# A change to a kernel

A Trainium2 kernel in raw Bass. Each change is traced through the code before it is run; then its result is given, and at the end why.

## The inputs

From the reference program:

~~~python
D_MODEL = 1024
BATCH = 1
SEQ = 256
DEPTH = 1
NORM_EPS = 1e-6
N_BRANCHES = 4
BRANCH_WIDTH = 512
D_FF = 4 * D_MODEL
Q_BLOCK = 128
DN_HEADS = 4
DN_HEAD_DIM = 128
DN_CONV = 4
DN_CHUNK = 64
MLA_HEADS = 4
MLA_Q_RANK = 256
MLA_KV_RANK = 128
MLA_NOPE = 128
MLA_ROPE = 64
MLA_V = 128
MLA_QK_DIM = MLA_NOPE + MLA_ROPE
ROPE_THETA = 10000.0
SG_GROUPS = 4
SG_GROUP_DIM = 128
SG_CHUNK = 128
FOX_HEADS = 4
FOX_HEAD_DIM = 128
IN_SPLITS = (
    3 * DN_HEADS * DN_HEAD_DIM,
    DN_HEADS * DN_HEAD_DIM,
    DN_HEADS,
    DN_HEADS,
    MLA_Q_RANK,
    MLA_KV_RANK,
    MLA_ROPE,
    SG_GROUPS * SG_GROUP_DIM,
    SG_GROUPS * SG_GROUP_DIM,
    3 * FOX_HEADS * FOX_HEAD_DIM,
    FOX_HEADS,
    N_BRANCHES * D_MODEL,
)
D_IN = sum(IN_SPLITS)
DEPTH_2 = 2
PLE_DIM = 256
N_EVEN = (DEPTH_2 + 1) // 2
N_ODD = DEPTH_2 // 2
SSD_HEADS = 16
SSD_HEAD_DIM = 64
SSD_INNER = SSD_HEADS * SSD_HEAD_DIM
SSD_GROUPS = 2
SSD_HPG = SSD_HEADS // SSD_GROUPS
SSD_STATE = 128
def setup_inputs(seed=0):
    out = dict(first_inputs(seed))
    for name, value in second_inputs(seed + 1).items():
        if name != "x":
            out[name + "_2"] = value
    return out
def setup_inputs(seed=0):
    import zlib
    import numpy as np
    out = dict(_drawn_inputs(seed))
    spreads = {}
    factors = {'mla_q_norm_g': 5.233,
     'mla_kv_norm_g': 3.37,
     'mla_qk_q_g': 5.053,
     'mla_qk_k_g': 5.242,
     'fox_q_norm_g': 4.035,
     'fox_k_norm_g': 4.323,
     'ssd_conv_b_2': 8.0,
     'ssd_d_2': 47.886,
     'ssd_norm_w_2': 200.0,
     'b_qkv_2': 8.0,
     'attn_sinks_2': 8.0,
     'b_o_2': 5.099,
     'b_ple_gate_2': 8.0,
     'dn_a_log': 32.6,
     'sg_v_norm_g': 3.476,
     'dn_dt_bias': 8.0,
     'dn_out_norm_g': 3.189}
    for name, (base, spread) in spreads.items():
        noise = np.random.default_rng([zlib.crc32(name.encode()), seed]).standard_normal(out[name].shape)
        drawn = base * np.exp(spread * noise) if base else spread * noise
        out[name] = jnp.asarray(drawn.astype(out[name].dtype))
    for name, factor in factors.items():
        out[name] = (out[name] * factor).astype(out[name].dtype)
    return out
~~~

## The kernel

This version passes the check below. Parts that the changes do not touch are left out, as marked.

~~~python
from contextlib import ExitStack
import numpy as np
import concourse.bass as bass
from concourse import mybir
F32 = mybir.dt.float32
F32R = mybir.dt.float32r
I32 = mybir.dt.int32
ACT = mybir.ActivationFunctionType
ALU = mybir.AluOpType
AX_X = mybir.AxisListType.X
P = 128
TOK = 256
NT = TOK // P
D = 1024
KD = D // P
BANK = 512
NEG = -1.0e30
DN_H = 4
DH = 128
W = 512
# ... lines 21 to 24 left out
(O_DN, O_Z, O_A, O_B, O_CQ, O_CKV, O_KR, O_SU, O_SV, O_FOX, O_FF, O_GATE) = (
    [sum(IN_SIZES[:i]) for i in range(len(IN_SIZES))])
ABC = O_SU - O_A
SSD_H, SSD_D, SSD_N, SSD_G = 16, 64, 128, 2
# ... lines 29 to 31 left out
PLE = 256
AH, AKV, AD = 16, 4, 64
# ... lines 34 to 39 stand in the diff
APART = 4
AHEAD = SPLIT - 1
# ... lines 42 to 48 stand in the diff
        g.append((n, "w_in", KD, O_DN + j * W, W, "F"))
    g.append(("abc", "w_in", KD, O_A, ABC + DN_H, "T"))
    g.append(("z", "w_in", KD, O_Z, W, "T"))
# ... lines 52 to 70 left out
    for c in range(2):
        g.append((f"wo{c}", "w_out", KD, c * W, W, "T"))
    for c in range(DFF // W):
        g.append((f"f1_{c}", "w_ff1", KD, c * W, W, "F"))
# ... lines 75 to 84 stand in the diff
    for part, k0 in (("a", KD), ("b", 0)):
        for c in range(2):
            g.append((f"mo{c}{part}", "w_out_mix", KD, c * W, W, "T", k0))
# ... lines 88 to 106 left out
    chunks, units, left = {}, [], [0, 0]
    for n, (name, w, kt, c0, width, mode, *k0) in enumerate(g):
        first, k0 = len(units), k0[0] if k0 else 0
# ... lines 110 to 113 left out
        chunks[name] = (n, first, len(units), kt, width, mode, left[n % 2])
# ... lines 115 to 118 left out
def turn_plan():
    plan, at = {}, 0
# ... lines 121 to 126 left out
def const_table():
    i = np.arange(P)
    same = (i[:, None] // 64) == (i[None, :] // 64)
    parts = {
        "eps6": np.full((P, 1), 1e-6),
        "eps5": np.full((P, 1), 1e-5),
# ... lines 133 to 139 stand in the diff
        "open": np.zeros((P, P)),
        "causal1": np.where(i[None, :] <= i[:, None], 0.0, NEG),
# ... lines 142 to 151 stand in the diff
        at += a.shape[1]
        cols.append(np.asarray(a, np.float32))
    return np.ascontiguousarray(np.concatenate(cols, axis=1))
# ... lines 155 to 161 left out
def starts(table):
    out, at = {}, 0
# ... lines 164 to 167 left out
def build(nc, a, out):
    chunks, units = gemm_plan()
# ... lines 170 to 173 left out
    C = CONST
    ctx = ExitStack()
    with ctx:
# ... lines 177 to 184 left out
        XThi = sb("XThi", [P, KD, TOK], F32R)
        XTlo = sb("XTlo", [P, KD, TOK], F32R)
# ... lines 187 to 194 left out
        logit = sb("logit", [P, NT, 16])
        sp_y = sb("sp_y", [P, NT, 16])
# ... lines 197 to 202 left out
        def con(name):
            at, n = C[name]
            return ct[:, at:at + n]
        ident = con("ident")
# ... lines 207 to 210 left out
        def headv(name):
            at = head_at[name]
            return heads[:, at:at + dict(HEADS)[name]]
# ... lines 214 to 235 left out
        gcs = sb("gcs", [P, 4, 4], where=m1)
# ... lines 237 to 251 left out
        dn = sb("dn", [P, 13, 1024], where=m1a)
# ... lines 253 to 284 left out
        PThi = sb("PThi", [P, 2, TOK], F32R)
        PTlo = sb("PTlo", [P, 2, TOK], F32R)
        dtv = sb("dtv", [P, NT, SSD_H])
        da = sb("da", [P, NT, SSD_H])
        ea2 = sb("ea2", [P, SSD_H])
# ... lines 290 to 305 left out
        zz = sb("zz", [P, NT, D], where=m3)
# ... lines 307 to 338 left out
        scale = dn[:, 9, 0:NT * P].rearrange("p (t s) -> p t s", t=NT)
        d_sq = dn[:, 7:9, :].rearrange("p a b -> p (a b)")
# ... lines 341 to 349 stand in the diff
        pm = ctx.enter_context(nc.psum_tensor("pm", [P, 4, BANK], F32))
        names = """p0_in f_rows x_in x1_in id_in r_in eye c_in k_in w_hi w_lo w_used evac0 evac1 t_pe t_hi t_lo rstd xn cols dn_sq
            dn_l2 dn_rn dn_qkn sp_in sp_e dn_g dn_gc dn_gcs dn_gex dn_rows dn_e0 dn_egr dn_e dn_kk dn_lt dn_kv
# ... lines 353 to 359 stand in the diff
        s_raw = [sem(f"s_raw{i}") for i in range(RAW)]
        evac = (S["evac0"], S["evac1"])
        def evac_at(name):
            return evac[chunks[name][0] % 2], chunks[name][6]
        arrived, per_slot = [], [0] * RAW
        for u, (w, k, nk, c0, width) in enumerate(units):
            per_slot[u % RAW] += len(pieces(c0, width))
            arrived.append(per_slot[u % RAW])
        def landed(name):
            return chunks[name][2]
        def begun(name, n):
            return chunks[name][1] + n
        def branch_tiles(i):
            at = 4 * (0, 0, 1, 1)[i]
            return slice(at, at + 4)
        def accT(name):
            n, _, _, _, w, _, _ = chunks[name]
            return acc[:, n % 2, :, 0:w]
# ... lines 378 to 385 left out
        def heads_tiles(br, st):
            at = branch_tiles((1, 3)[st // 2]).start + 2 * (st % 2)
            return br[:, at:at + 2, :].rearrange("p a b -> p (a b)")
        def score_side(st, i):
            at = 3 * P + 8 * i
# ... lines 391 to 396 stand in the diff
        @block.sync
        def _(sp_):
            sp_.dma_start(X[:, 0, :], a["x"][0:P, :]).then_inc(S["x_in"], 16)
            sp_.dma_start(X[:, 1, :], a["x"][P:2 * P, :]).then_inc(S["x1_in"], 16)
            for u, (w, k, nk, c0, width) in enumerate(units):
# ... lines 402 to 405 left out
                at = 0
                for col, n in pieces(c0, width):
                    src = a[w][k * P:(k + nk) * P, col:col + n].rearrange("(k p) n -> p k n", p=P)
                    sp_.dma_start(raw[:, u % RAW, 0:nk, at:at + n], src).then_inc(s_raw[u % RAW], 16)
# ... lines 410 to 413 left out
            for t in range(NT):
                sp_.wait_ge(S["x_end"], 4 + t)
                sp_.dma_start(rows_out[:, t, W:D], X[:, t, W:D]).then_inc(S["out_done"], 16)
            sp_.wait_ge(S["out_done"], 48)
        @block.gpsimd
        def _(pool):
            for u, (w, k, nk, c0, width) in enumerate(units):
                pool.wait_ge(S["w_hi"], u + 1)
                nc.gpsimd.tensor_tensor(wlo[:, u % SPLIT, 0:nk, 0:width], raw[:, u % RAW, 0:nk, 0:width],
                                        whi[:, u % SPLIT, 0:nk, 0:width].bitcast(F32),
                                        ALU.subtract).then_inc(S["w_lo"], 1)
        @block.scalar
        def _(act):
            seq = [0]
            def link(ins):
                seq[0] += 1
                ins.then_inc(S["act_seq"], 1)
                act.wait_ge(S["act_seq"], seq[0])
            def fn(out_, in_, func, **k):
                return nc.scalar.activation(out_, in_, func, **k)
            def logs():
                nc.scalar.preload_act_table_set("natural_log_exp_and_others")
            split = [0]
            def high_halves(until):
                while split[0] < min(until, len(units)):
                    u = split[0]
                    w, k, nk, c0, width = units[u]
                    act.wait_ge(s_raw[u % RAW], 16 * arrived[u])
                    if u >= SPLIT:
                        act.wait_ge(S["w_used"], u - SPLIT + 1)
                    fn(whi[:, u % SPLIT, 0:nk, 0:width], raw[:, u % RAW, 0:nk, 0:width],
                       ACT.Copy).then_inc(S["w_hi"], 1)
                    split[0] += 1
# ... lines 447 to 449 left out
            def leave(name, out_, func=ACT.Copy):
                ready(name)
                view = accF(name) if chunks[name][5] == "F" else accT(name)
                fn(out_, view, func).then_inc(evac_at(name)[0], 1)
            def turn(name, hi, gain=None, first=0, stop=None):
                g0, n, nf = turns[name]
                for g in range(first, n if stop is None else stop):
                    k = min(2, nf - 2 * g)
                    act.wait_ge(S["t_pe"], g0 + g + 1)
                    bank = pm[:, (g0 + g) % 4, 0:k * TOK].rearrange("p (f t) -> p f t", t=TOK)
                    if gain is None:
                        fn(hi[:, 2 * g:2 * g + k, :], bank, ACT.Copy).then_inc(S["t_hi"], 1)
                    else:
                        for f in range(k):
                            last = fn(hi[:, 2 * g + f, :], bank[:, f, :], ACT.Copy, scale=gain(2 * g + f))
                        last.then_inc(S["t_hi"], 1)
            def turn_tile(name, hi, t):
                g0 = turns[name][0]
                for h in range(2):
                    g = g0 + 2 * t + h
                    act.wait_ge(S["t_pe"], g + 1)
                    bank = pm[:, g % 4, :].rearrange("p (f t) -> p f t", t=P)
# ... lines 472 to 487 left out
            rstd(rs[:, 0:NT], ss[:, 0:NT], D, eps6).then_inc(S["rstd"], 1)
            act.wait_ge(S["cols"], 1)
            fn(colA[:], pm[:, 0, 0:n_a], ACT.Copy)
            fn(colB[:], pm[:, 0, P:P + n_b], ACT.Copy).then_inc(S["cols"], 1)
            act.wait_ge(S["cols"], 2)
# ... lines 493 to 512 left out
            fn(abc[:], accT("abc")[:, :, 0:ABC], ACT.Copy).then_inc(evac_at("abc")[0], 1)
# ... lines 514 to 527 left out
            logs()
            act.wait_ge(S["dn_gcs"], 1)
# ... lines 530 to 536 stand in the diff
            leave("fq", fx[:, :, 0:W])
            high_halves(begun("fk", 3) + AHEAD)
            leave("fk", fx[:, :, W:2 * W])
# ... lines 540 to 553 stand in the diff
            logs()
            fn(rs1[:, 0:16], rs1[:, 0:16], ACT.Exp, scale=-0.5).then_inc(S["f_rn"], 1)
# ... lines 556 to 598 left out
            fn(BRhi[:, branch_tiles(2), :].rearrange("p a b -> p (a b)"),
               pm[:, 0:2, :].rearrange("p a b -> p (a b)"), ACT.Copy).then_inc(S["s_hi"], 1)
# ... lines 601 to 689 left out
            rstd(rs[:, 0:NT], ss[:, 0:NT], D, eps6).then_inc(S["rstd"], 1)
            high_halves(landed("f1_0") + AHEAD)
            act.wait_ge(S["r_row"], 1)
            fn(rb[:], pm[:, 0, 0:TOK], ACT.Copy).then_inc(S["r_rowc"], 1)
            for c in range(DFF // W):
                high_halves(landed(f"f1_{c}") + AHEAD)
                act.wait_ge(S["f1_r"], c + 1)
                if c >= 1:
                    act.wait_ge(S["f1_lo"], c)
                link(fn(f1s[:], f1r[:], ACT.Square))
                fn(FFhi[:, 4 * c:4 * c + 4, :], f1s[:], ACT.Copy).then_inc(S["f1_hi"], 1)
# ... lines 701 to 704 left out
            act.dma_start(pin[:], a["p0"].rearrange("(t p) d -> p t d", p=P)).then_inc(S["p_in"], 16)
            high_halves(landed("f2_1") + AHEAD)
            turn("x3", XThi, first=2)
            high_halves(landed("xbc1") + AHEAD)
# ... lines 709 to 730 stand in the diff
                act.wait_ge(S["b_yd"], b + 1)
                t, cols = b // 2, slice((b % 2) * W, (b % 2 + 1) * W)
                return fn((xe, hst)[t][:, cols], yd[:, t, cols], ACT.Square, accum_out=ss[:, b:b + 1])
            for hb in range(8):
                act.wait_ge(S["b_e0"], hb + 1)
# ... lines 736 to 743 stand in the diff
                if hb in (4, 6):
# ... lines 745 to 748 left out
            for c in range(2):
# ... lines 750 to 752 left out
                fn(BYhi[:, 8 + 4 * c:12 + 4 * c, :], accF(f"sb{c}"), ACT.Copy).then_inc(S["c_hi"], 1)
# ... lines 754 to 764 left out
            def feed_forward(i):
# ... lines 766 to 775 left out
                for c in range(-(-DFF2 // W)):
# ... lines 777 to 783 left out
                    fn(Hhi[:, 4 * c:4 * c + nf, :], fh[:, 0:nf, :], ACT.Copy).then_inc(S["h_hi"], 1)
# ... lines 785 to 861 left out
        def _(v):
            seq = [0]
            V = nc.vector
            def link(ins):
                seq[0] += 1
                ins.then_inc(S["dve_seq"], 1)
                v.wait_ge(S["dve_seq"], seq[0])
            def turn(name, hi, lo, gain=None, first=0, stop=None):
                g0, n, nf = turns[name]
                for g in range(first, n if stop is None else stop):
                    k = min(2, nf - 2 * g)
                    v.wait_ge(S["t_hi"], g0 + g + 1)
                    bank = pm[:, (g0 + g) % 4, 0:k * TOK].rearrange("p (f t) -> p f t", t=TOK)
                    if gain is None:
                        V.tensor_tensor(lo[:, 2 * g:2 * g + k, :], bank, hi[:, 2 * g:2 * g + k, :].bitcast(F32),
                                        ALU.subtract).then_inc(S["t_lo"], 1)
                    else:
                        for f in range(k):
                            last = V.scalar_tensor_tensor(
                                out=lo[:, 2 * g + f, :], in0=bank[:, f, :], scalar=gain(2 * g + f),
                                in1=hi[:, 2 * g + f, :].bitcast(F32), op0=ALU.mult, op1=ALU.subtract)
                        last.then_inc(S["t_lo"], 1)
# ... lines 884 to 911 left out
            def softplus_tail(x, y, n, bank, first=64, step=64):
                at = [bank[:, first + step * i:first + step * i + NT * n].rearrange("p (t h) -> p t h", t=NT) for i in range(3)]
                z, p, o = at[0:3]
                zs_, z2 = (b[:, :, 0:n] for b in (sp_z, sp_z2))
                link(V.tensor_scalar(z, y, 2.0, None, ALU.add))
                link(V.reciprocal(z, z))
                V.tensor_tensor(zs_, z, y, ALU.mult)
                link(V.tensor_tensor(p, z, y, ALU.mult))
                link(V.tensor_tensor(z2, p, zs_, ALU.mult))
                link(V.tensor_scalar(p, z2, 1.0 / 17, 1.0 / 15, ALU.mult, ALU.add))
                link(V.tensor_tensor(p, p, z2, ALU.mult))
                for k in (13, 11, 9, 7, 5, 3):
                    link(V.scalar_tensor_tensor(out=p, in0=p, scalar=1.0 / k, in1=z2, op0=ALU.add, op1=ALU.mult))
                V.tensor_scalar(sp[:, :, 0:n], x, 0.0, None, ALU.max)
                link(V.scalar_tensor_tensor(out=p, in0=p, scalar=1.0, in1=zs_, op0=ALU.add, op1=ALU.mult))
                link(V.scalar_tensor_tensor(out=o, in0=p, scalar=2.0, in1=sp[:, :, 0:n], op0=ALU.mult, op1=ALU.add))
                return o
# ... lines 929 to 948 left out
            for i, turn_at in ((0, 0.25), (1, 0.0)):
# ... lines 950 to 952 left out
                parts = (6.28125, 0.00193500518798828125, 2 * np.pi - 6.28125 - 0.00193500518798828125)
# ... lines 954 to 981 left out
            v.wait_ge(S["w_used"], landed("abc"))
# ... lines 983 to 997 left out
            softplus = softplus_tail(logit[:, :, 0:8], sp_y[:, :, 0:8], 8, free, 0, 16)
# ... lines 999 to 1007 left out
            V.tensor_tensor(kT, pm[:, 2:4, :].rearrange("p a b -> p (a b)"), kT, ALU.mult).then_inc(S["dn_qkn"], 1)
# ... lines 1009 to 1012 left out
            link(V.tensor_copy(gcs[:, 0:2, :], sums[:, 0:2, :]))
            V.tensor_tensor(gcs[:, 2:4, :], sums[:, 2:4, :], gcs[:, 0:2, :], ALU.subtract).then_inc(S["dn_gcs"], 1)
# ... lines 1015 to 1039 stand in the diff
            V.tensor_tensor(ht(d_kbe), kp, heads_of(gex[:, 2]), ALU.mult)
# ... lines 1041 to 1064 stand in the diff
                if s == 2:
                    v.wait_ge(*evac_at("z"))
                    V.tensor_tensor(zs[:].rearrange("p t (k s) -> p t k s", s=P),
# ... lines 1068 to 1076 stand in the diff
            u4 = d_u.rearrange("p (h t s) -> p h t s", h=4, t=NT)
            vn4 = d_vn.rearrange("p (h t s) -> p h t s", h=4, t=NT)
            for n in range(4):
                t, r = n // 2, 64 * (n % 2)
                if n == 0:
                    v.wait_ge(S["dn_uws"], 1)
# ... lines 1083 to 1089 left out
                if n == 0:
                    V.tensor_copy(d_s, pm[:, 3, :]).then_inc(S["sc_s"], 1)
                    v.wait_ge(S["f_rn"], 1)
                    V.tensor_tensor(fx[:, :, 0:D].rearrange("p t (k d) -> p t k d", d=DH),
                                    fx[:, :, 0:D].rearrange("p t (k d) -> p t k d", d=DH),
                                    rs1[:, 0:16].rearrange("p (t k) -> p t k", t=NT).unsqueeze(3)
                                    .to_broadcast([P, NT, 8, DH]), ALU.mult).then_inc(S["f_xn"], 1)
# ... lines 1097 to 1139 left out
            for g in range(4):
                half = pm[:, g // 2, (g % 2) * TOK:(g % 2 + 1) * TOK].rearrange("p (n t) -> p n t", n=NT)
# ... lines 1142 to 1235 left out
            def added(name, c):
                v.wait_ge(S["w_used"], landed(name))
                x = X[:, :, c * W:(c + 1) * W]
                V.tensor_tensor(x, accT(name), x, ALU.add).then_inc(evac_at(name)[0], 1)
# ... lines 1240 to 1248 left out
            for c in range(DFF // W):
                v.wait_ge(S["w_used"], landed(f"f1_{c}"))
                if c >= 1:
                    v.wait_ge(S["f1_hi"], c)
# ... lines 1253 to 1256 left out
                V.engine_nop().then_inc(S["f1_r"], 1)
                v.wait_ge(S["f1_hi"], c + 1)
                V.tensor_tensor(FFlo[:, 4 * c:4 * c + 4, :], f1s[:], FFhi[:, 4 * c:4 * c + 4, :].bitcast(F32),
                                ALU.subtract).then_inc(S["f1_lo"], 1)
# ... lines 1261 to 1268 left out
            for j in range(3):
                v.wait_ge(S["w_used"], landed(f"xbc{j}"))
# ... lines 1271 to 1278 left out
                    if back < 3:
                        link(last)
# ... lines 1281 to 1304 stand in the diff
            v.wait_ge(S["s_cb"], 1)
            V.tensor_tensor(cbm[:], pm[:, 0, :].rearrange("p (k s) -> p k s", s=P),
                            con("tri").unsqueeze(1).to_broadcast([P, 4, P]), ALU.mult)
            v.wait_ge(S["s_ac"], 1)
            sums = pm[:, 2, 0:3 * SSD_H].rearrange("p (k h) -> p k h", k=3)
            link(V.tensor_copy(acs[:, 0:2, :], sums[:, 0:2, :]))
            V.tensor_tensor(acs[:, 2, :], sums[:, 2, :], acs[:, 0, :], ALU.subtract).then_inc(S["s_acc"], 1)
# ... lines 1312 to 1318 left out
            def short_input(c):
                v.wait_ge(S["w_used"], landed(f"sh{c}"))
# ... lines 1321 to 1335 left out
            def short_output(c):
                v.wait_ge(S["w_used"], landed(f"sb{c}"))
# ... lines 1338 to 1359 left out
                                       op0=ALU.min, op1=ALU.mult).then_inc(S["b_m"], 1)
            def finished(b):
# ... lines 1362 to 1368 stand in the diff
            decays(1)
            for hb in range(8):
# ... lines 1371 to 1400 left out
            def normed(n, at, turned, t):
# ... lines 1402 to 1411 left out
                for c in range(2):
                    cols = slice(c * W, (c + 1) * W)
# ... lines 1414 to 1437 left out
            def feed_forward(i):
# ... lines 1439 to 1453 left out
                def gate(part, c, t, whole=True):
                    cols = slice(c * W, (c + 1) * W)
# ... lines 1456 to 1524 left out
        def _(pe):
            T = nc.tensor
            def turn(name, src, first=0, stop=None):
                g0, n, nf = turns[name]
                for g in range(first, n if stop is None else stop):
                    if g0 + g >= 4:
                        pe.wait_ge(S["t_lo"], g0 + g - 3)
                    for f in range(min(2, nf - 2 * g)):
                        for t in range(NT):
                            k = 2 * g + f
                            last = T.transpose(pm[:, (g0 + g) % 4, f * TOK + t * P:f * TOK + (t + 1) * P],
                                               src[:, t, k * P:(k + 1) * P], ident)
                    last.then_inc(S["t_pe"], 1)
# ... lines 1538 to 1563 left out
            def tiles_apart(name, hi, lo, half, between=None, apart=APART):
                n, first, end, kt, width, mode, left = chunks[name]
# ... lines 1566 to 1578 left out
            def product(name, hi, lo, start=0, stop=None, ready=None):
                n, first, end, kt, width, mode, left = chunks[name]
# ... lines 1581 to 1609 left out
            def mm(o, lhs, rhs, start=True, stop=True, **k):
                return T.matmul(o, lhs, rhs, start=start, stop=stop, **k)
            def flat(i, n=P):
                return pm[:, i // BANK, i % BANK:i % BANK + n]
# ... lines 1614 to 1617 left out
            T.transpose(pm[:, 0, P:P + n_b], rowsB[0:n_b, :], ident[0:n_b, 0:n_b]).then_inc(S["cols"], 1)
            pe.wait_ge(S["x1_in"], 16)
            pe.wait_ge(S["cols"], 2)
# ... lines 1621 to 1635 left out
            def from_x(name, start=0, stop=None):
                product(name, XThi, XTlo, start, stop)
# ... lines 1638 to 1649 left out
            mm(pm[:, 0, 20:24], con("tri"), nlf[:, 1, :], start=False).then_inc(S["dn_gc"], 1)
# ... lines 1651 to 1661 left out
            pe.wait_ge(S["dn_e0"], 1)
            pe.wait_ge(S["dn_egr"], 1)
# ... lines 1664 to 1671 stand in the diff
            for i in range(0, 1024, P):
                T.transpose(flat(i), kT[:, i:i + P], ident)
                last = T.transpose(flat(2 * BANK + i), d_v[:, i:i + P], ident)
            last.then_inc(S["dn_kv"], 1)
            from_x("fk", 3, 4)
# ... lines 1677 to 1687 stand in the diff
                for hf in range(2):
                    if s == 1:
# ... lines 1690 to 1712 stand in the diff
            for n in range(4):
                t, r = n // 2, 64 * (n % 2)
                rows = slice(r, r + 64)
                def tile(h):
                    return (h * NT + t) * P
                o_bank = pm[rows, 1 + t, :]
                if n:
# ... lines 1720 to 1725 left out
                    for h in range(4):
                        mm(o_bank[:, h * P:(h + 1) * P], qT[:, tile(h) + r:tile(h) + r + 64],
                           d_s[:, h * P:(h + 1) * P], start=h == 0, stop=False, skip_group_check=True)
# ... lines 1729 to 1735 stand in the diff
                last.then_inc(S["sc_su"], 1)
                from_x(*(("su", 1, 2), ("su", 3, 4), ("gate0_0", 1, 2), ("gate0_0", 3, 4))[n])
# ... lines 1738 to 1743 left out
            def half(name, hi, lo, u, i):
                n, first, _, kt, width, mode, _ = chunks[name]
# ... lines 1746 to 1749 left out
                at, k = (first + u) % SPLIT, UK * u + i
# ... lines 1751 to 1767 left out
                if i == 1:
                    last.then_inc(S["w_used"], 1)
# ... lines 1770 to 1909 left out
            product("xbc0", XThi, XTlo, 1, ready=turned("x3"))
# ... lines 1911 to 1926 stand in the diff
                for g in range(2):
# ... lines 1928 to 1930 left out
            last.then_inc(S["s_cb"], 1)
            for g in range(2):
                last = T.transpose(pm[:, 1, g * P:(g + 1) * P], xbcT[:, 8 + g, 0:P], ident)
            last.then_inc(S["s_bt"], 1)
# ... lines 1935 to 1947 stand in the diff
            last.then_inc(S["s_yo"], 1)
            def rows(hb):
# ... lines 1950 to 1958 left out
            def heads_out(hb):
                b, half = hb // 2, hb % 2
# ... lines 1961 to 1963 left out
                for r in range(4):
                    at = (4 * half + r) * SSD_D
# ... lines 1966 to 1983 stand in the diff
            from_x("sh1")
            from_x("sb1")
# ... lines 1986 to 2019 left out
            pe.wait_ge(S["p_in"], 32)
# ... lines 2021 to 2109 left out
    def flat(name, *shape):
        return np.ascontiguousarray(inputs[name]).reshape(shape)
# ... lines 2112 to 2145 left out
~~~

## The check

Each version is built for the chip and then run in the instruction-level simulator with its race detector on. The run must end, and the outputs must be finite and agree with the reference within bounds. A version can fail by a data race, a semaphore race, a deadlock, NaN or inf, wrong values, a read of memory that it has not written, or a refusal by the build. The simulator fills memory that was never written with NaN and refuses most reads of bytes that still belong to an earlier tile.

## Change 1, to the kernel above

~~~diff
--- before.py
+++ after.py
@@ -34,6 +34,7 @@
 M_XBC, M_DT, M_B = D, D + XBC, D + XBC + SSD_H
 M_C, M_H = M_B + D, M_B + 2 * D
 ALPHA = 4 ** 0.25
+ZA, ZB = 336, 344
 UK = 2
 RAW = 5
 SPLIT = 6
@@ -42,7 +43,11 @@
 PARTIAL = ("mo0a", "mo1a", "ao0a", "ao1a", "ao0b", "ao1b")
 CONTINUED = ("mo0b", "mo1b", "ao0b", "ao1b", "ao0c", "ao1c")
 def pieces(c0, width):
-    return ((c0, ABC), (O_FF, DN_H)) if width == ABC + DN_H else ((c0, width),)
+    if width == ABC + DN_H:
+        return (c0, ABC), (O_FF, DN_H)
+    if width == SSD_H + ZA:
+        return (c0, SSD_H), (0, ZA)
+    return ((c0, width),)
 def gemm_plan():
     g = []
     for j, n in enumerate(("dq", "dk", "dv")):
@@ -75,10 +80,11 @@
     for c in range(2):
         g.append((f"f2_{c}", "w_ff2", DFF // P, c * W, W, "T"))
     for c in range(3):
+        if c == 2:
+            g.append(("dt", "w_in_mix", KD, M_DT, SSD_H + ZA, "T"))
         g.append((f"xbc{c}", "w_in_mix", KD, M_XBC + c * W, W, "F"))
-    g.append(("dt", "w_in_mix", KD, M_DT, SSD_H, "T"))
     for c in range(2):
-        g.append((f"mz{c}", "w_in_mix", KD, c * W, W, "T"))
+        g.append((f"mz{c}", "w_in_mix", KD, ZA + c * ZB, ZB, "T"))
     for c in range(2):
         for n, o in (("sc", M_C), ("sh", M_H), ("sb", M_B)):
             g.append((f"{n}{c}", "w_in_mix", KD, o + c * W, W, "F"))
@@ -133,7 +139,7 @@
         "freq": np.broadcast_to(
             (np.float32(10000.0) ** (-np.arange(0, ROPE, 2, dtype=np.float32) / ROPE))[None], (P, ROPE // 2)),
         "ident": np.eye(P),
-        "tri64": (i[:, None] <= i[None, :]) & same, "strict64": (i[:, None] < i[None, :]) & same,
+        "tri64": (i[:, None] <= i[None, :]) & same,
         "blk64": same, "tri": i[:, None] <= i[None, :], "ones": np.ones((P, P)),
         "strict": i[:, None] < i[None, :],
         "causal0": np.where(i[None, :] <= i[:, None], 0.0, NEG),
@@ -142,10 +148,12 @@
         "prev": np.where(i[None, :] > i[:, None], 0.0, NEG),
         "causal2": np.where(i[None, :] <= i[:, None], 0.0, NEG),
     }
+    r, c = i[:, None] % 64, i[None, :64]
+    parts["tri64c"] = r <= c
+    parts["identc"] = r == c
     for s in range(6):
         h = 1 << s
-        parts[f"lvl{s}"] = ((i[:, None] // (2 * h) == i[None, :] // (2 * h))
-                            & ((i[:, None] // h) % 2 == 0) & ((i[None, :] // h) % 2 == 1))
+        parts[f"lvl{s}"] = (r // (2 * h) == c // (2 * h)) & ((r // h) % 2 == 0) & ((c // h) % 2 == 1)
     at, cols = 0, []
     for n, a in parts.items():
         CONST[n] = (at, a.shape[1])
@@ -341,9 +349,10 @@
         qT, kT = dn[:, 4, :], dn[:, 5, :]
         qT4, kT4, vT4 = (dn[:, 4 + i, :].rearrange("p (h t) -> p h t", h=4) for i in range(3))
         d_v = dn[:, 6, :]
-        d_e, d_lt, d_at, d_egr, d_br = dn[:, 2, :], dn[:, 1, :], dn[:, 3, :], dn[:, 9, :], dn[:, 0, :]
+        d_e, d_lt, d_at, d_br = (dn[:, i, 0:W] for i in (2, 1, 3, 0))
+        d_egr = dn[:, 9, :]
         d_kbe, d_kdec, d_vb = dn[:, 7, :], dn[:, 8, :], dn[:, 0, :]
-        d_x, d_y, d_t1, d_mls = dn[:, 10, :], dn[:, 11, :], dn[:, 12, :], (dn[:, 6, :], dn[:, 2, :])
+        d_x, d_y, d_t1, d_mls = dn[:, 10, 0:W], dn[:, 11, 0:W], dn[:, 12, 0:W], (dn[:, 6, 0:W], dn[:, 2, 0:W])
         d_u, d_w, d_vn, d_s, d_o, d_osq = (
             dn[:, 6, :], dn[:, 12, :], dn[:, 1, :], dn[:, 10, 0:W], dn[:, 5, :], dn[:, 2, :])
         acc = ctx.enter_context(nc.psum_tensor("acc", [P, 2, NT, BANK], F32))
@@ -353,7 +362,7 @@
             dn_vb dn_y1 dn_ml dn_xn dn_zg dn_t1 dn_t1c dn_pq dn_y dn_uw dn_uws sc_ws sc_vn sc_su sc_s dn_osq dn_oss dn_orn dn_o
             m_cn m_cn2 m_in m_sqs m_ss m_rn m_ang m_cs m_rope m_tn m_tnc m_tr m_trc a_sc a_s a_e a_p a_pt a_ptc
             a_o a_hi a_lo f_sq f_ss f_rn f_xn f_t f_tc f_cum f_d s_sq s_ss s_rn s_v s_w s_wt s_mx s_m s_hi s_lo
-            g_done f1_r f1_hi f1_lo silu2 p_in dt_in dt_e dt_g s_cb s_xs s_xsc s_xd s_bt s_btc s_ac
+            g_done f1_r f1_hi f1_lo silu2 p_in dt_in dt_e dt_done s_cb s_xs s_xsc s_xd s_bt s_btc s_ac
             s_acc s_eac s_xe s_st s_stc s_yo s_yod b_row b_e0 b_e b_m b_y b_yd y_z y_ss y_n c_out c_hi c_lo
             ln_in ln_sum ln_rs xh h_x h_hi h_lo a_kd g_x g_s x_end r_row r_rowc t_half q_in act_seq dve_seq fin out_done""".split()
         S = {n: sem(n) for n in names}
@@ -391,6 +400,12 @@
             return pm[:, 2 * (st % 2), at:at + 4].rearrange("p (h j) -> p h j", h=2)
         FILLED = [begun("aq1", 1), begun("aq1", 2), begun("ao0a", 0), begun("ao1a", 0), begun("ao0b", 0),
                   begun("ao1b", 0), begun("ao0c", 0), begun("ao0c", 1)]
+        def diag(j):
+            return slice(64 * j, 64 * j + 64)
+        def own(first, j):
+            return pm[diag(j), first:first + 2, :].rearrange("p a (k s) -> p (a k) s", s=P)[:, :, diag(j)]
+        def by_tile(ap):
+            return ap.rearrange("p (k s) -> p k s", s=64)
         def level_end(s):
             return begun("fv", s + 2) if s < 3 else begun("sv", s - 2)
         block = ctx.enter_context(nc.Block())
@@ -530,7 +545,8 @@
             fn(gex[:, 0:2, :, :], gcs[:].rearrange("p (k t) h -> p k t h", k=2), ACT.Exp).then_inc(S["dn_gex"], 1)
             act.wait_ge(S["dn_rows"], 1)
             act.wait_ge(S["dn_qkn"], 1)
-            fn(d_br, pm[:, 2:4, :].rearrange("p a b -> p (a b)"), ACT.Copy)
+            for j in range(2):
+                fn(by_tile(d_br[diag(j)]), own(2, j), ACT.Copy)
             act.wait_ge(S["dn_e0"], 1)
             fn(d_e, d_e, ACT.Exp).then_inc(S["dn_e"], 1)
             fn(d_egr, pm[:, 0:2, :].rearrange("p a b -> p (a b)"), ACT.Exp).then_inc(S["dn_egr"], 1)
@@ -540,14 +556,15 @@
             for s in range(6):
                 for hf in range(2):
                     act.wait_ge(S["dn_t1"], 2 * s + hf + 1)
-                    fn((d_t1 if s else d_x)[:, hf * W:(hf + 1) * W], pm[:, 2 * hf, :], ACT.Copy).then_inc(S["dn_t1c"], 1)
+                    cols = slice(hf * TOK, (hf + 1) * TOK)
+                    fn((d_t1 if s else d_x)[:, cols], pm[:, 2 * hf, 0:TOK], ACT.Copy).then_inc(S["dn_t1c"], 1)
                 high_halves(level_end(s) + AHEAD)
                 if s == 3:
                     leave("fv", fx[:, :, 2 * W:3 * W])
             fn(merged[:], fx[:, :, 0:D], ACT.Square).then_inc(S["f_sq"], 1)
             act.wait_ge(S["dn_uw"], 1)
             fn(d_u, pm[:, 0:2, :].rearrange("p a b -> p (a b)"), ACT.Copy)
-            fn(d_w, pm[:, 2:4, :].rearrange("p a b -> p (a b)"), ACT.Copy).then_inc(S["dn_uws"], 1)
+            fn(d_w.rearrange("p (k j s) -> p j k s", j=2, s=64), pm[:, 2:4, :].rearrange("p j (k s) -> p j k s", s=64), ACT.Copy).then_inc(S["dn_uws"], 1)
             nc.scalar.preload_act_table_set("natural_log")
             act.wait_ge(S["f_ss"], 1)
             link(fn(rs1[:, 0:16], ss1[:, 0:16], ACT.Ln, scale=1.0 / DH, bias=eps6))
@@ -709,22 +726,28 @@
             def silu2(j):
                 act.wait_ge(*evac_at(f"xbc{j}"))
                 fn(xbcT[:, 4 * j:4 * j + 4, :], xbcT[:, 4 * j:4 * j + 4, :], ACT.Silu).then_inc(S["silu2"], 1)
-            for j in range(3):
-                silu2(j)
-                if j == 0:
-                    turn("p0", PThi)
-                if j < 2:
-                    high_halves(landed(("xbc1", "xbc2")[j]) + AHEAD)
+            silu2(0)
+            turn("p0", PThi)
+            high_halves(landed("xbc1") + AHEAD)
+            silu2(1)
+            high_halves(landed("dt") + AHEAD)
             logs()
             fn(ea2[:], headv("ssd_a_log"), ACT.Exp)
             act.wait_ge(S["dt_in"], 1)
             fn(sp_y[:], sp_y[:], ACT.Exp, scale=-1.0).then_inc(S["dt_e"], 1)
-            high_halves(begun("mz0", 2) + AHEAD)
+            high_halves(begun("xbc2", 2) + AHEAD)
+            act.wait_ge(S["dt_done"], 1)
+            fn(zz[:, :, 0:ZA], accT("dt")[:, :, SSD_H:], ACT.Silu).then_inc(evac_at("dt")[0], 1)
+            high_halves(landed("xbc2") + AHEAD)
+            silu2(2)
+            leave("mz0", zz[:, :, ZA:ZA + ZB], ACT.Silu)
+            logs()
+            high_halves(begun("mz1", 1) + AHEAD)
             act.wait_ge(S["s_bt"], 1)
             fn(bmt[:], pm[:, 1, 0:2 * P], ACT.Copy).then_inc(S["s_btc"], 1)
             act.wait_ge(S["s_acc"], 1)
             fn(eac[:], acs[:, 1:3, :], ACT.Exp).then_inc(S["s_eac"], 1)
-            high_halves(begun("mz1", 1) + AHEAD)
+            high_halves(begun("mz1", 3) + AHEAD)
             act.wait_ge(S["s_st"], 1)
             fn(hst[:], pm[:, 2:4, :].rearrange("p a b -> p (a b)"), ACT.Copy).then_inc(S["s_stc"], 1)
             def squares(b):
@@ -736,8 +759,7 @@
                 row = pm[:, row_bank(hb), :]
                 fn(row, row, ACT.Exp).then_inc(S["b_e"], 1)
                 if hb == 1:
-                    leave("mz0", zz[:, :, 0:W], ACT.Silu)
-                    leave("mz1", zz[:, :, W:D], ACT.Silu)
+                    leave("mz1", zz[:, :, ZA + ZB:D], ACT.Silu)
                     logs()
                 if hb in (1, 4, 7):
                     high_halves(begun("sc0", (1, 4, 7).index(hb)) + AHEAD)
@@ -1015,25 +1037,24 @@
             v.wait_ge(S["dn_rows"], 1)
             for h in range(4):
                 for t in range(NT):
-                    i = (h * NT + t) * P
-                    last = V.scalar_tensor_tensor(out=d_e[:, i:i + P], in0=pm[:, i // BANK, i % BANK:i % BANK + P],
-                                                  scalar=gcs[:, t, h:h + 1], in1=con("strict64"),
-                                                  op0=ALU.subtract, op1=ALU.mult)
+                    i = h * NT + t
+                    for j in range(2):
+                        last = V.tensor_scalar(d_e[diag(j), 64 * i:64 * i + 64], own(0, j)[:, i, :],
+                                               gcs[diag(j), t, h:h + 1], 0.0, ALU.subtract, ALU.min)
             last.then_inc(S["dn_e0"], 1)
             v.wait_ge(S["dn_gex"], 1)
             V.tensor_tensor(gex[:, 2], beta[:], gex[:, 0], ALU.mult)
             v.wait_ge(S["dn_kk"], 1)
             v.wait_ge(S["dn_e"], 1)
-            V.scalar_tensor_tensor(out=pm[:, 0:2, :].rearrange("p a b -> p (a b)"), in0=d_e, scalar=1.0,
-                                   in1=pm[:, 0:2, :].rearrange("p a b -> p (a b)"), op0=ALU.min, op1=ALU.mult)
-            V.scalar_tensor_tensor(out=pm[:, 2:4, :].rearrange("p a b -> p (a b)"), in0=d_e, scalar=1.0, in1=pm[:, 2:4, :].rearrange("p a b -> p (a b)"),
-                                   op0=ALU.min, op1=ALU.mult).then_inc(S["dn_lt"], 1)
+            for i in range(2):
+                last = V.scalar_tensor_tensor(out=pm[:, i, :], in0=d_e, scalar=1.0, in1=pm[:, i, :],
+                                              op0=ALU.min, op1=ALU.mult)
+            last.then_inc(S["dn_lt"], 1)
             v.wait_ge(S["dn_lt"], 1)
             v.wait_ge(S["dn_egr"], 1)
-            V.tensor_tensor(d_lt, pm[:, 0:2, :].rearrange("p a b -> p (a b)"), d_br, ALU.mult)
-            V.tensor_tensor(d_at.rearrange("p (k s) -> p k s", s=P),
-                            pm[:, 2:4, :].rearrange("p a (k s) -> p (a k) s", s=P),
-                            con("tri64").unsqueeze(1).to_broadcast([P, 8, P]), ALU.mult).then_inc(S["dn_lt"], 1)
+            V.tensor_tensor(d_lt, pm[:, 0, :], d_br, ALU.mult)
+            V.tensor_tensor(by_tile(d_at), by_tile(pm[:, 1, :]), con("tri64c").unsqueeze(1).to_broadcast([P, 8, 64]),
+                            ALU.mult).then_inc(S["dn_lt"], 1)
             v.wait_ge(S["dn_kv"], 1)
             kp = ht(pm[:, 0:2, :].rearrange("p a b -> p (a b)"))
             vp = ht(pm[:, 2:4, :].rearrange("p a b -> p (a b)"))
@@ -1041,24 +1062,23 @@
             V.tensor_tensor(ht(d_kdec), kp, heads_of(gex[:, 1]), ALU.mult)
             V.tensor_tensor(ht(d_vb), vp, heads_of(beta[:]), ALU.mult).then_inc(S["dn_vb"], 1)
             def level_mask(s):
-                V.tensor_tensor(d_mls[s % 2].rearrange("p (k s) -> p k s", s=P),
-                                d_lt.rearrange("p (k s) -> p k s", s=P),
-                                con(f"lvl{s}").unsqueeze(1).to_broadcast([P, 8, P]), ALU.mult).then_inc(S["dn_ml"], 1)
+                V.tensor_tensor(by_tile(d_mls[s % 2]), by_tile(d_lt),
+                                con(f"lvl{s}").unsqueeze(1).to_broadcast([P, 8, 64]), ALU.mult).then_inc(S["dn_ml"], 1)
             level_mask(0)
             v.wait_ge(S["dn_ml"], 1)
-            V.tensor_tensor(d_y.rearrange("p (k s) -> p k s", s=P), ident.unsqueeze(1).to_broadcast([P, 8, P]),
-                            d_mls[0].rearrange("p (k s) -> p k s", s=P), ALU.subtract).then_inc(S["dn_y1"], 1)
+            V.tensor_tensor(by_tile(d_y), con("identc").unsqueeze(1).to_broadcast([P, 8, 64]), by_tile(d_mls[0]),
+                            ALU.subtract).then_inc(S["dn_y1"], 1)
             level_mask(1)
             v.wait_ge(S["dn_y1"], 1)
             level_mask(2)
             V.tensor_tensor(qT, qT, d_egr, ALU.mult).then_inc(S["dn_y"], 1)
             for s in range(2, 6):
                 for hf in range(2):
-                    half = slice(hf * W, (hf + 1) * W)
+                    half = slice(hf * TOK, (hf + 1) * TOK)
                     v.wait_ge(S["dn_pq"], 2 * (s - 2) + hf + 1)
-                    V.tensor_tensor(d_x[:, half], d_x[:, half], pm[:, 2 * hf + 1, :], ALU.subtract)\
+                    V.tensor_tensor(d_x[:, half], d_x[:, half], pm[:, 2 * hf + 1, 0:TOK], ALU.subtract)\
                         .then_inc(S["dn_xn"], 1)
-                    V.tensor_tensor(d_y[:, half], d_y[:, half], pm[:, 2 * hf, :], ALU.subtract)\
+                    V.tensor_tensor(d_y[:, half], d_y[:, half], pm[:, 2 * hf, 0:TOK], ALU.subtract)\
                         .then_inc(S["dn_xn"], 1)
                 if s < 5:
                     level_mask(s + 1)
@@ -1068,9 +1088,9 @@
                                     zs[:].rearrange("p t (k s) -> p t k s", s=P),
                                     o_g[:].unsqueeze(1).unsqueeze(1).to_broadcast([P, NT, 4, P]), ALU.mult)
             for hf in range(2):
-                half = slice(hf * W, (hf + 1) * W)
+                half = slice(hf * TOK, (hf + 1) * TOK)
                 v.wait_ge(S["dn_pq"], 8 + hf + 1)
-                V.tensor_tensor(d_y[:, half], d_y[:, half], pm[:, 2 * hf, :], ALU.subtract).then_inc(S["dn_y"], 1)
+                V.tensor_tensor(d_y[:, half], d_y[:, half], pm[:, 2 * hf, 0:TOK], ALU.subtract).then_inc(S["dn_y"], 1)
             v.wait_ge(S["f_sq"], 1)
             V.tensor_reduce(ss1[:, 0:16], merged[:].rearrange("p t (k d) -> p (t k) d", d=DH), AX_X, ALU.add)\
                 .then_inc(S["f_ss"], 1)
@@ -1281,24 +1301,26 @@
                 last.then_inc(evac_at(f"xbc{j}")[0], 1)
                 if j == 1:
                     turn("p0", PThi, PTlo)
+                    v.wait_ge(S["w_used"], landed("dt"))
+                    gd = accT("dt")[:, :, 0:SSD_H]
+                    link(V.tensor_tensor(gd, gd, headv("ssd_dt_bias").unsqueeze(1).to_broadcast([P, NT, SSD_H]),
+                                         ALU.add))
+                    link(V.tensor_copy(logit[:], gd))
+                    V.scalar_tensor_tensor(out=sp_y[:], in0=gd, scalar=-1.0, in1=logit[:], op0=ALU.mult,
+                                           op1=ALU.max).then_inc(S["dt_in"], 1)
                     v.wait_ge(S["s_xs"], 1)
                     for t in range(NT):
                         V.tensor_tensor(by_head(yd[:, t, :]),
                                         by_head(pm[:, 2 * t:2 * t + 2, :].rearrange("p a b -> p (a b)")),
                                         per_head(headv("ssd_d")), ALU.mult)
-            v.wait_ge(S["w_used"], landed("dt"))
-            gd = accT("dt")
-            link(V.tensor_tensor(gd, gd, headv("ssd_dt_bias").unsqueeze(1).to_broadcast([P, NT, SSD_H]), ALU.add))
-            link(V.tensor_copy(logit[:], gd))
-            V.scalar_tensor_tensor(out=sp_y[:], in0=gd, scalar=-1.0, in1=logit[:], op0=ALU.mult,
-                                   op1=ALU.max).then_inc(S["dt_in"], 1)
-            v.wait_ge(S["dt_e"], 1)
-            softplus = softplus_tail(logit[:], sp_y[:], SSD_H, acc[:, chunks["dt"][0] % 2, 0, :])
-            V.tensor_copy(dtv[:], softplus)
-            V.scalar_tensor_tensor(out=da[:], in0=softplus, scalar=-1.0,
-                                   in1=ea2[:].unsqueeze(1).to_broadcast([P, NT, SSD_H]),
-                                   op0=ALU.mult, op1=ALU.mult).then_inc(evac_at("dt")[0], 1)
-            v.wait_ge(*evac_at("dt"))
+                    v.wait_ge(S["dt_e"], 1)
+                    softplus = softplus_tail(logit[:], sp_y[:], SSD_H,
+                                             acc[:, chunks["dt"][0] % 2, 0, SSD_H + ZA:BANK], 0, 32)
+                    V.tensor_copy(dtv[:], softplus)
+                    V.scalar_tensor_tensor(out=da[:], in0=softplus, scalar=-1.0,
+                                           in1=ea2[:].unsqueeze(1).to_broadcast([P, NT, SSD_H]),
+                                           op0=ALU.mult, op1=ALU.mult).then_inc(S["dt_done"], 1)
+            v.wait_ge(S["dt_done"], 1)
             for t in range(NT):
                 x = by_head(pm[:, 2 * t:2 * t + 2, :].rearrange("p a b -> p (a b)"))
                 V.tensor_tensor(by_head(xdt[:, t, :]), x, per_head(dtv[:, t, :]), ALU.mult).then_inc(S["s_xd"], 1)
@@ -1362,7 +1384,9 @@
                 y = yd[:, b // 2, (b % 2) * W:(b % 2 + 1) * W]
                 v.wait_ge(S["b_y"], 2 * b + 2)
                 link(V.tensor_tensor(pm[:, 2, :], pm[:, 2, :], y, ALU.add))
-                v.wait_ge(*evac_at(f"mz{b % 2}"))
+                v.wait_ge(*evac_at("dt"))
+                for c in range(2):
+                    v.wait_ge(*evac_at(f"mz{c}"))
                 V.tensor_tensor(y, pm[:, 2, :], zz[:, b // 2, (b % 2) * W:(b % 2 + 1) * W], ALU.mult)\
                     .then_inc(S["b_yd"], 1)
             decays(0)
@@ -1664,8 +1688,10 @@
             for h in range(4):
                 for t in range(NT):
                     i = (h * NT + t) * P
-                    mm(flat(i), kT[:, i:i + P], kT[:, i:i + P])
-                    last = mm(flat(2 * BANK + i), kT[:, i:i + P], qT[:, i:i + P])
+                    for j in range(2):
+                        at, cols = i // 2, slice(i + 64 * j, i + 64 * j + 64)
+                        mm(pm[diag(j), 0, at:at + 64], kT[:, cols], kT[:, cols])
+                        last = mm(pm[diag(j), 1, at:at + 64], kT[:, cols], qT[:, cols])
             last.then_inc(S["dn_kk"], 1)
             from_x("fk", 1, 3)
             pe.wait_ge(S["dn_lt"], 2)
@@ -1677,11 +1703,15 @@
             from_x("fv", 0, 1)
             pe.wait_ge(S["dn_vb"], 1)
             pe.wait_ge(S["dn_y1"], 1)
+            def blocks(hf, bank, lhs, rhs):
+                for k in range(4):
+                    for j in range(2):
+                        at = slice(hf * TOK + 64 * k, hf * TOK + 64 * k + 64)
+                        moving = ident[diag(j), diag(j)] if rhs is None else rhs[diag(j), at]
+                        last = mm(pm[diag(j), 2 * hf + bank, 64 * k:64 * k + 64], lhs[diag(j), at], moving)
+                return last
             for hf in range(2):
-                for j in range(4):
-                    i = hf * W + j * P
-                    last = T.transpose(pm[:, 2 * hf, j * P:(j + 1) * P], d_y[:, i:i + P], ident)
-                last.then_inc(S["dn_t1"], 1)
+                blocks(hf, 0, d_y, None).then_inc(S["dn_t1"], 1)
             from_x("fv", 1, 2)
             for s in range(1, 6):
                 pe.wait_ge(S["dn_ml"], s + 1)
@@ -1690,23 +1720,22 @@
                         pe.wait_ge(S["dn_t1c"], hf + 1)
                     else:
                         pe.wait_ge(S["dn_xn"], 4 * (s - 2) + 2 * hf + 2)
-                    for j in range(4):
-                        i = hf * W + j * P
-                        last = mm(pm[:, 2 * hf, j * P:(j + 1) * P], d_mls[s % 2][:, i:i + P], d_x[:, i:i + P])
-                    last.then_inc(S["dn_t1"], 1)
+                    blocks(hf, 0, d_mls[s % 2], d_x).then_inc(S["dn_t1"], 1)
                 for hf in range(2):
                     pe.wait_ge(S["dn_t1c"], 2 * s + hf + 1)
-                    for j in range(4):
-                        i = hf * W + j * P
-                        if s < 5:
-                            mm(pm[:, 2 * hf + 1, j * P:(j + 1) * P], d_y[:, i:i + P], d_t1[:, i:i + P])
-                        last = mm(pm[:, 2 * hf, j * P:(j + 1) * P], d_t1[:, i:i + P], d_y[:, i:i + P])
-                    last.then_inc(S["dn_pq"], 1)
+                    if s < 5:
+                        blocks(hf, 1, d_y, d_t1)
+                    blocks(hf, 0, d_t1, d_y).then_inc(S["dn_pq"], 1)
                 from_x(*(("fv", s + 1, s + 2) if s < 3 else ("sv", s - 3, s - 2)))
             pe.wait_ge(S["dn_y"], 3)
-            for i in range(0, 1024, P):
-                mm(flat(i), d_y[:, i:i + P], d_vb[:, i:i + P])
-                last = mm(flat(2 * BANK + i), d_kbe[:, i:i + P], d_y[:, i:i + P])
+            for i in range(8):
+                at, cols = slice(64 * i, 64 * i + 64), slice(P * i, P * i + P)
+                for j in range(2):
+                    mm(flat(P * i)[diag(j)], d_y[diag(j), at], d_vb[diag(j), cols])
+            for i in range(8):
+                for j in range(2):
+                    last = mm(pm[:, 2 + j, 64 * i:64 * i + 64], d_kbe[diag(j), P * i:P * i + P],
+                              d_y[diag(j), 64 * i:64 * i + 64])
             last.then_inc(S["dn_uw"], 1)
             from_x("sv", 3, 4)
             from_x("su", 0, 1)
@@ -1729,7 +1758,7 @@
                 pe.wait_ge(S["sc_vn"], n + 1)
                 for h in range(4):
                     i = tile(h)
-                    last = mm(o_bank[:, h * P:(h + 1) * P], d_at[rows, i + r:i + r + 64], d_vn[rows, i:i + P],
+                    last = mm(o_bank[:, h * P:(h + 1) * P], d_at[rows, i // 2:i // 2 + 64], d_vn[rows, i:i + P],
                               start=n == 0 and h == 0, stop=True, skip_group_check=True)
                     if n < 3:
                         last = mm(pm[:, 3, h * P:(h + 1) * P], d_kdec[rows, i:i + P], d_vn[rows, i:i + P])
@@ -1911,16 +1940,17 @@
             product("xbc1", XThi, XTlo)
             pe.wait_ge(S["p_in"], 16)
             turn("p0", pin)
-            product("xbc2", XThi, XTlo, 0, 3)
+            product("dt", XThi, XTlo)
+            product("xbc2", XThi, XTlo, 0, 1)
             pe.wait_ge(S["silu2"], 2)
             pe.wait_ge(*turned("p0")(0))
             for t in range(NT):
                 for f in range(8):
                     last = T.transpose(flat(t * D + f * P), xbcT[:, f, t * P:(t + 1) * P], ident)
             last.then_inc(S["s_xs"], 1)
-            product("xbc2", XThi, XTlo, 3, 4)
-            product("dt", XThi, XTlo)
-            from_x("mz0", 0, 2)
+            product("xbc2", XThi, XTlo, 1, 4)
+            from_x("mz0")
+            from_x("mz1", 0, 1)
             pe.wait_ge(S["s_xd"], 2)
             pe.wait_ge(S["silu2"], 3)
             for c in range(2):
@@ -1935,13 +1965,13 @@
             for c in range(2):
                 mm(pm[:, 2, c * SSD_H:(c + 1) * SSD_H], con("tri"), da[:, c, :])
             mm(pm[:, 2, 2 * SSD_H:3 * SSD_H], ones, da[:, 0, :]).then_inc(S["s_ac"], 1)
-            from_x("mz0", 2, 4)
+            from_x("mz1", 1, 3)
             pe.wait_ge(S["s_btc"], 1)
             pe.wait_ge(S["s_xe"], 1)
             for g in range(2):
                 last = mm(pm[:, 2 + g, :], bmt[:, g * P:(g + 1) * P], xe[:, g * W:(g + 1) * W])
             last.then_inc(S["s_st"], 1)
-            from_x("mz1", 0, 1)
+            from_x("mz1", 3, 4)
             pe.wait_ge(S["s_stc"], 1)
             for g in range(2):
                 last = mm(pm[:, 2 + g, :], xbcT[:, 10 + g, P:2 * P], hst[:, g * W:(g + 1) * W])
@@ -1966,18 +1996,16 @@
                     x = (b % 2) * W + at
                     last = mm(pm[:, 2, at:at + SSD_D], em[:, hb % 4, r, :], xdt[:, b // 2, x:x + SSD_D])
                 last.then_inc(S["b_y"], 1)
-            from_x("mz1", 1, 2)
             rows(0)
             rows(1)
-            from_x("mz1", 2, 4)
+            from_x("sc0", 0, 1)
             rows(2)
             for hb in range(8):
                 if hb in (0, 3, 6):
-                    from_x("sc0", hb // 3, hb // 3 + 1)
+                    from_x("sc0", hb // 3 + 1, hb // 3 + 2)
                 heads_out(hb)
                 if hb < 5:
                     rows(hb + 3)
-            from_x("sc0", 3, 4)
             from_x("sh0")
             from_x("sb0")
             from_x("sc1")
~~~

### Trace

1. The hunks, in diff order.
 - Constants `ZA, ZB = 336, 344`. `pieces` gains a case for width 352.
 - `gemm_plan`: "dt" moves before "xbc2" and is widened to 16+336 columns; "mz0/mz1" become 344 wide.
 - `const_table`: `strict64` goes; `tri64c` and `identc` come (64 columns); the `lvl` masks halve.
 - `d_e, d_lt, d_at, d_br, d_x, d_y, d_t1, d_mls` shrink to 512 columns.
 - Semaphore `dt_g` becomes `dt_done`. Helpers `diag`, `own` and `by_tile` are added.
 - ACT: `d_br` in two halves, 256-column copies, a permuted `d_w`; a new order for silu2, dt, mz0 and mz1.
 - DVE: compact decay, mask and inverse steps; dt inside `j == 1`; `finished` waits for three chunks.
 - PE: `kk` into banks 0 and 1, `blocks`, a new u/w product, compact `d_at`, a new product order.

2. Weight columns. mz0 covers 336..679 and mz1 680..1023, so with dt's (0,336) all 1024 gate columns are covered once. `pieces` at 352 yields 16+336, in the order in which `accT("dt")` is read (`0:SSD_H`, then `SSD_H:`). The other special width is ABC+4 = 456+4 = 460, so the two cases do not clash. `per_slot` and the SP loop both use `pieces`, so `arrived` agrees with the two DMAs. Whether a left-out chunk has width 352 is not printed.

3. Constants: 128 columns leave, 128 come, and six masks lose 64 each, so the table shrinks. With r = partition mod 64, `lvl` and `tri64c` equal the old block-diagonal masks restricted to the own half. Left-out uses of `strict64` or `dt_g` cannot be seen; no printed line keeps either.

4. Decay. `own(0, j)[:, i, :]` is pm[64j.., tile i, columns 64j..64j+63]; output `d_e[diag(j), 64*i:64*i+64]` and scalar `gcs[diag(j), t, h:h+1]` start in the same partitions. Does dropping the strict mask change a value? For r<c the difference is nonpositive and kept. For r≥c, `min 0` bounds the exponent; `lvl` removes all of these entries, and `tri64c` all but r=c, where exp(0)=1. Values agree, and no overflow arises.

5. Banks at kk. ACT reads banks 2 and 3 for `d_br` while DVE reads 0 and 1: different banks. ACT reads 0 and 1 only after `dn_e0`. PE writes 0 and 1 after `dn_e0` and `dn_egr`. The columns are at = i//2 = 0,64,...,448, for both halves, so all 512 columns on 128 partitions are written before DVE reads them. Transposes into banks 0..3 wait for `dn_lt` 2; DVE reached that after `dn_e`, which ACT raised after both `d_br` copies. Closed.

6. Reuse of dn rows. `d_vb` (row 0) overwrites `d_br` after `dn_kv`, which follows `dn_lt` 2 and so the last `d_br` read. `d_mls[0]` (row 6) overwrites `d_v` after PE's `dn_kv`. `level_mask(0)` reads `d_lt`, complete by the same chain.

7. `blocks`, first trip hf=0,k=0,j=0: lhs partitions 0..63, output partitions 0..63, bank 0, columns 0..63. Last, hf=1,k=3,j=1: operand columns 448..511, partitions 64..127, bank 2, columns 192..255. Do two row tiles collide in one bank? The Trainium skill's PSUM page names a collision for different row tiles in one bank × quadrant; here j=0 uses quadrants 0,1 and j=1 quadrants 2,3. No collision. Each product is a single start matmul, so a bit clear in the bank loses no partial sum. Identity as the moving operand returns lhs transposed. Copies and subtractions read exactly 0:TOK.

8. Inverse handshakes, s=1 / 3 / 5: `dn_t1` reaches 2s+hf+1, `dn_t1c` the same; for s=3 PE waits `dn_xn` 4+2hf+2, matching four increments per s on DVE. `dn_pq` for s=5 reaches 9 and 10; DVE waits 8+hf+1. The Trainium skill says matmuls complete in program order, so the last one's increment covers the j=0 ones.

9. u and w. u: `flat(P*i)[diag(j)]`, own rows, own quadrants. w: all 128 output partitions, contraction over half j. Does that put two row tiles in one quadrant? Bank `2 + j` separates them, so each bank sees one row tile. ACT's permute reads (j,k,s) and writes column 128k+64j+s, the old `d_w` layout. The scan's `d_at[rows, i//2:i//2+64]` with i=(2h+t)·128 gives 64(2h+t), the compact tile. Tile shapes K=64 with output at `rows`, and K=128 with output at `rows`, both occur in the scan.

10. Chunk parity, taking xbc0 as E: xbc1 O, dt E, xbc2 O, mz0 E, mz1 O, sc0 E. Later parities do not move. Each has one evacuation increment: dt's moves from DVE to the ACT Silu. On E: xbc0 (DVE), dt (ACT after `dt_done`), mz0 (ACT); on O: xbc1 and xbc2 (DVE), mz1. Reuse of `acc` orders each against the next, provided the left-out part of `product` waits on `left`, as that field suggests. With each evacuation ordered against the next in this way, no other increment meets early the values that `finished` waits for.

11. Deadlock walk, four units per chunk, xbc0 at U: dt U+8, xbc2 U+12, mz0 U+16, mz1 U+20, sc0 U+24. `high_halves(N+5)` needs unit N-2 used.
 - Before silu2, until U+13: needs U+6, inside xbc1. All of dt and xbc2's first unit become ready.
 - PE: xbc1, turn p0, dt. ACT turns p0, silu2(1), then until U+17: needs U+10 of dt, whose bank only needs xbc0's evacuation. Closes.
 - `dt_in` comes from DVE after turn p0 and landed dt. ACT raises `dt_e`, then until U+19: needs U+12, PE's `xbc2, 0, 1`. Closes.
 - ACT waits `dt_done`; DVE first needs `s_xs`, which needs silu2=2, p0 turned and that first xbc2 unit: all past.
 - ACT Silu of dt, until U+21: needs U+14; units 13..15 were already split. silu2(2) waits DVE's xbc2. mz0 needs dt's evacuation, given, and units to U+19, split.
 - Until U+26 needs U+19. PE mz1 first unit, then `s_xd` and `silu2` 3, given. `s_bt`, `s_acc`; until U+28 needs U+21, in PE's `mz1, 1, 3` before `s_st`. Closes.
 - sc0 units U+24..27 are all split before the head loop; mz1 leaves at hb=1 with its product complete.

12. Softplus scratch: columns 352..511 of dt's bank, three slices of 32 at 0, 32 and 64, within 160 and outside the 352 product columns. Each is written before it is read. ACT reads that bank only after `dt_done`, raised by DVE's last scratch read; PE's mz0 waits for ACT's evacuation. Meanwhile PE writes only O in `acc`. Is `da` complete for PE's cumulative sums? PE waits `s_xd` 2, issued after DVE's own wait on `dt_done`.

13. `zz` is now written earlier, beside xbc2. Its region `m3` may overlay older tiles; the layout is left out. The write follows dt's product, and so the whole first feed-forward. Slices 0:336, 336:680 and 680:1024 are written before any read, as `finished` waits for all three. The exp after mz0's Silu is preceded by `logs()`; Silu after exp without a preload already stood at hb=1.

14. Weighing. No fault was found. The riskiest access is ACT's early read of dt's bank beside DVE's scratch, closed by `act.wait_ge(S["dt_done"], 1)`; next are the half-array products, closed by disjoint quadrants and by bank `2 + j`. What remains open is the unseen overlay of `zz`. The forecast is a pass.

Verdict before the run: it passes the check (chance of passing: 87 in 100).

### Result

The version passed the check. It also gave the right result on a Trainium2 chip.

## Why change 1 passed

A near version failed with a data race:

~~~text
PsumBankConflict: PSUM bank conflict (core 0): PE WRITE(pm) and the earlier PE WRITE(pm) both use PSUM bank 7, partitions 0-31, and nothing orders them: the earlier instruction is PE instruction #920 and engine PE is only synchronized with PE instructions through #890. PSUM collision: two Tensor Engine matmuls from different row tiles (stationary operands at SBUF partitions 64 and 0, tiling mode 64x128) write the same PSUM bank quadrant (partitions 0-127 and 0-127) without ordering. The PE array runs different row tiles of one tiling mode concurrently; on trn2 this is NRT error 1004 (PSUM_COLLISION) at 4 or more fp32 columns per matmul and silently wrong sums at 1-2 columns.
[cut]
~~~

From that version to this one:

~~~diff
--- before.py
+++ after.py
@@ -565,5 +565,5 @@
             act.wait_ge(S["dn_uw"], 1)
             fn(d_u, pm[:, 0:2, :].rearrange("p a b -> p (a b)"), ACT.Copy)
-            fn(d_w, pm[:, 2:4, :].rearrange("p a b -> p (a b)"), ACT.Copy).then_inc(S["dn_uws"], 1)
+            fn(d_w.rearrange("p (k j s) -> p j k s", j=2, s=64), pm[:, 2:4, :].rearrange("p j (k s) -> p j k s", s=64), ACT.Copy).then_inc(S["dn_uws"], 1)
             nc.scalar.preload_act_table_set("natural_log")
             act.wait_ge(S["f_ss"], 1)
@@ -1733,8 +1733,8 @@
                 for j in range(2):
                     mm(flat(P * i)[diag(j)], d_y[diag(j), at], d_vb[diag(j), cols])
-            for i in range(4):
-                for k, j in ((i, 0), (i + 4, 1), (i + 4, 0), (i, 1)):
-                    last = mm(flat(2 * BANK + P * k + 64 * j, 64), d_kbe[diag(j), P * k:P * k + P],
-                              d_y[diag(j), 64 * k:64 * k + 64])
+            for i in range(8):
+                for j in range(2):
+                    last = mm(pm[:, 2 + j, 64 * i:64 * i + 64], d_kbe[diag(j), P * i:P * i + P],
+                              d_y[diag(j), 64 * i:64 * i + 64])
             last.then_inc(S["dn_uw"], 1)
             from_x("sv", 3, 4)
~~~

The half-array w product was the likeliest place to break. Each matmul contracts 64 rows, `d_kbe[diag(j), P * i:P * i + P]`, yet writes all 128 output partitions, so the two row tiles cannot be kept apart by quadrant. `pm[:, 2 + j, 64 * i:64 * i + 64]` keeps them apart by bank: j=0 writes only pm bank 2, j=1 only pm bank 3. Earlier `blocks` writes to banks 2 and 3 from both row tiles are ordered by `pe.wait_ge(S["dn_y"], 3)`.

The near version wrote `flat(2 * BANK + P * k + 64 * j, 64)`, whose bank is 2 + k//4 and does not depend on j. Its order `(i, 0), (i + 4, 1), (i + 4, 0), (i, 1)` put stationary operands at partitions 64 and 0 into one bank. The message reports that, mode 64x128, partitions 0-127 both, PSUM bank 7. That is likely pm bank 3, since `acc` fills four banks before `pm`; the pair is likely k=4, j=1 then j=0.

The rule, in the message and on the PSUM skill page: different row tiles of one tiling mode must not write one bank × quadrant unordered. The page measures error 1004, or silently wrong sums at 1-2 columns.

The `d_w` copy permutes (j, k, s) back to column 128k+64j+s, so the scan reads its old layout.

The trace in hindsight. The forecast was right. Step 9 decided it: it asked whether two row tiles share a quadrant and closed with "Bank `2 + j` separates them". It left unsaid that `blocks` had used banks 2 and 3 from both row tiles before, which the `dn_y` wait orders. Steps 2, 3, 10 and 13 rested partly on left-out lines: other chunk widths, other uses of removed names, the bank wait in `product`, and the overlay of `zz`. The simulator pass settles these doubts for that run, and the chip run gave the right result.

To carry over. When a full-height matmul is cut into two 64-row halves that each write all 128 output partitions, check that the PSUM bank depends on the row half, or that a wait orders the halves, and that the evacuating copy restores the old layout.
